# A change to a kernel

A Trainium2 kernel in raw Bass. Each change is traced through the code before it is run; then its result is given, and at the end why.

## The inputs

From the reference program:

~~~python
D_MODEL = 1024
BATCH = 1
SEQ = 512
DEPTH = 1
DEC_BATCH = 1
DEC_SEQ = 64
PAST_LEN = 512
CHUNK = 64
SSM_WIDTH = D_MODEL
SSM_GROUP = 16
SSM_GROUPS = SSM_WIDTH // SSM_GROUP
SSM_STATE = 64
N_HEADS = 16
HEAD_DIM = 64
N_KV_HEADS = 4
Q_PER_KV = N_HEADS // N_KV_HEADS
ATT_WIDTH = N_HEADS * HEAD_DIM
KV_WIDTH = N_KV_HEADS * HEAD_DIM
WINDOW = 128
WIN_CHUNKS = WINDOW // CHUNK
N_MEM = 256
X_HEADS = 4
X_HEAD_DIM = D_MODEL // X_HEADS
X_WIDTH = X_HEADS * X_HEAD_DIM
D_FF = 4 * D_MODEL
EPS = 1e-6
NEG_INF = -1e30
OFF_Q = SSM_WIDTH
OFF_K = OFF_Q + ATT_WIDTH
OFF_V = OFF_K + KV_WIDTH
OFF_GS = OFF_V + KV_WIDTH
OFF_GA = OFF_GS + D_MODEL
IN_WIDTH = OFF_GA + D_MODEL
kernel_name = "hybrid_s5_swa_streaming_step"
~~~

The reference program's inputs, by name, type and shape:

~~~text
x_prompt: float32 [1, 512, 1024]
x_sample: float32 [1, 64, 1024]
mem_prompt: float32 [1, 256, 1024]
cache_win_k: float32 [1, 1, 128, 4, 64]
cache_win_v: float32 [1, 1, 128, 4, 64]
state_ssm_re: float32 [1, 1, 64, 64]
state_ssm_im: float32 [1, 1, 64, 64]
cache_mem_k: float32 [1, 1, 256, 4, 256]
cache_mem_v: float32 [1, 1, 256, 4, 256]
norm_mix_pre: float32 [1, 1024]
norm_mix_post: float32 [1, 1024]
w_in: float32 [1, 1024, 4608]
ssm_a_re: float32 [1, 64, 64]
ssm_a_im: float32 [1, 64, 64]
ssm_log_dt: float32 [1, 64]
ssm_b_re: float32 [1, 64, 64, 16]
ssm_b_im: float32 [1, 64, 64, 16]
ssm_c_re: float32 [1, 64, 16, 64]
ssm_c_im: float32 [1, 64, 16, 64]
ssm_d: float32 [1, 1024]
w_glu: float32 [1, 1024, 1024]
attn_sinks: float32 [1, 16]
p_ssm: float32 [1, 1024, 1024]
p_att: float32 [1, 1024, 1024]
w_out: float32 [1, 1024, 1024]
norm_x_pre: float32 [1, 1024]
norm_x_post: float32 [1, 1024]
norm_mem: float32 [1, 1024]
w_xq: float32 [1, 1024, 1024]
w_xk: float32 [1, 1024, 1024]
w_xv: float32 [1, 1024, 1024]
w_xo: float32 [1, 1024, 1024]
norm_ff_pre: float32 [1, 1024]
norm_ff_post: float32 [1, 1024]
w_ff1: float32 [1, 1024, 4096]
w_ff2: float32 [1, 4096, 1024]
~~~

## The kernel

This version passes the check below. Parts that the changes do not touch are left out, as marked.

~~~python
import math
from contextlib import ExitStack
import concourse.bass as bass
from concourse import mybir
F32 = mybir.dt.float32
F32R = mybir.dt.float32r
I32 = mybir.dt.int32
ACT = mybir.ActivationFunctionType
ALU = mybir.AluOpType
AX = mybir.AxisListType
P = 128
D = 1024
KT = D // P
TP, TS = 512, 64
TT = TP + TS
# ... lines 16 to 20 left out
KV = NKV * HD
PAIRS = 32
SB = 4
NB = TT // SB
NBP = TP // SB
PB = 4
MAGIC = 1.5 * 2.0 ** 23
TWO_PI = 2 * math.pi
C1 = 6.28125
C2 = 0.0019350051879882812
C3 = TWO_PI - C1 - C2
T_Z, T_PATT, T_GLU, T_PSSM, T_WOUT = 0, 36, 44, 52, 60
T_XK, T_XV, T_XQ, T_XO, T_FF = 68, 76, 84, 92, 100
# ... lines 34 to 41 stand in the diff
class Chain:
    def __init__(self, eng, sem):
        self.eng, self.sem, self.base, self.k, self.i, self.per = eng, sem, 0, 0, None, 0
# ... lines 45 to 48 left out
    def enter(self, i, first, per):
        self.base += self.k - first * per
        self.k, self.i, self.per, self.first = 0, i, per, first
    def leave(self, end):
        assert self.k == self.per, (self.k, self.per)
        self.base += end * self.per
        self.k, self.i = 0, None
def build(nc, a):
    ds = bass.ds
    ctx = ExitStack()
    with ctx:
# ... lines 60 to 70 left out
        ident = at(0, "ident", [P, P])
        ones = at(512, "ones", [P, P])
        gains = at(1024, "gains", [P, 64])
        eps = at(1280, "eps", [P, 1])
        halfpi = at(1312, "halfpi", [P, 1])
        sink = at(1344, "sink", [P, 8])
        cidx = at(1376, "cidx", [P, NB])
        cmask = at(1952, "cmask", [P, NB])
        fin = at(2528, "fin", [P, 2, PAIRS, 2])
        init = at(3040, "init", [P, 2, PAIRS])
# ... lines 81 to 96 left out
        sq = at(N0, "sq", [P, 2, TT])
        raw = at(N0 + 2 * TT * 4, "raw", [P, 2, TT])
# ... lines 99 to 110 left out
        def nxt(name, shape, dt=F32):
            n = 4
            for s in shape[1:]:
                n *= s
            r = at(off[0], name, shape, dt)
            off[0] += (n + 31) // 32 * 32
            return r
# ... lines 118 to 139 stand in the diff
        npwi = at(N0 + 4 * TT * 4 + 1024, "npwi", [P, 5, PAIRS])
        thl = at(N0 + 4 * TT * 4 + 1664, "thl", [P, 3, PAIRS])
        earg = raw
# ... lines 143 to 146 left out
        vp = nxt("vp", [P, 9, KV])
        bias = nxt("bias", [P, 8, 192])
# ... lines 149 to 156 left out
        kout = nxt("kout", [P, 2, KV])
        fout = nxt("fout", [PAIRS, 4, P])
# ... lines 159 to 162 left out
        bH = at(S0, "bH", [P, KT, TT], F32R)
        bL = at(S0 + KT * TT * 4, "bL", [P, KT, TT], F32R)
# ... lines 165 to 183 left out
        gp = ctx.enter_context(nc.psum_tensor("gp", [P, 4, 512], F32))
        sp_ = ctx.enter_context(nc.psum_tensor("sp", [P, 4, 512], F32))
        x_copy = nc.dram_tensor("x_scratch", (P, KT * TT), F32).ap()
# ... lines 187 to 192 stand in the diff
        x_spilled = sem("x_spilled")
        x_back = sem("x_back")
        v_read = sem("v_read")
# ... lines 196 to 208 left out
        state_stored = sem("state_stored")
# ... lines 210 to 213 left out
        evac_act = sem("evac_act")
        evac_dve = sem("evac_dve")
        in_h = sem("in_h")
        in_l = sem("in_l")
        raw_ready = sem("raw_ready")
# ... lines 219 to 247 left out
        tab_ps = sem("tab_ps")
        xtab_cp = sem("xtab_cp")
        toep_cp = sem("toep_cp")
# ... lines 251 to 257 stand in the diff
        y_evac = sem("y_evac")
        gelu_done = sem("gelu_done")
        fin_ps = sem("fin_ps")
        fin_cp = sem("fin_cp")
        va_ps = sem("va_ps")
        va_cp = sem("va_cp")
# ... lines 264 to 320 left out
        def _(sp):
# ... lines 322 to 325 left out
            for i, (t0, n) in enumerate(tok):
                src = a["x_prompt"][0, t0:t0 + n, :] if i < 4 else a["x_sample"][0]
# ... lines 328 to 333 left out
            for i, name in enumerate(("ssm_a_re", "ssm_a_im", None, "state_ssm_re", "state_ssm_im")):
                if name:
                    src = a[name][0] if len(a[name].shape) == 3 else a[name][0, 0]
# ... lines 337 to 353 left out
            for t0, name in ((T_PATT, "p_att"), (T_GLU, "w_glu"), (T_PSSM, "p_ssm"), (T_WOUT, "w_out"), (T_XK, "w_xk"),
                             (T_XV, "w_xv"), (T_XQ, "w_xq"), (T_XO, "w_xo")):
                for j in range(8):
                    load_w(t0 + j, j % 2, w_of[name][:, :, j * P:(j + 1) * P])
                    if t0 == T_PATT and j >= 3:
                        load_gate = j - 3
                        if load_gate == 0:
# ... lines 361 to 363 left out
                            sp.wait_ge(y_ps, 8)
# ... lines 365 to 390 left out
            for h in range(2):
# ... lines 392 to 394 left out
                sp.dma_start(a["y_sample"][0][:, c], yst[0:TS, 4, c]).then_inc(stored, 16)
            sp.wait_ge(stored, 16 * 6)
            sp.wait_ge(state_stored, 16 * 8)
            sp.wait_ge(mem_stored, 16 * 2)
        @block.gpsimd
        def _(pool):
# ... lines 401 to 405 left out
            seq(g.tensor_scalar(cmask[:], cidx[:], 1.0, 0.0, ALU.min, ALU.add))
            seq(g.memset(ident[:], 0.0))
            g.affine_select(out=ident[:], in_=ident[:], compare_op=ALU.not_equal, fill=1.0, base=0,
# ... lines 409 to 415 stand in the diff
            def phase_args(m):
                sh = [P, PB, NB]
                th = bk(thl[:, 0, ds(PB * m, PB)], sh)
                tl = bk(thl[:, 1, ds(PB * m, PB)], sh)
                ci = cidx[:].unsqueeze(1).broadcast_to(sh)
                e0 = earg[:, 0].rearrange("p (j c) -> p j c", j=PB)
                e1 = earg[:, 1].rearrange("p (j c) -> p j c", j=PB)
# ... lines 423 to 427 left out
                g.tensor_tensor(e0, e0, e1, ALU.add).then_inc(earg_ready, 1)
            def in_table(m):
                pool.wait_ge(tab_ps, m)
                sh = [P, PB, SB, 16]
                for c, (f0, f1, op) in enumerate(((0, 1, ALU.subtract), (1, 0, ALU.add))):
                    for i, (f, b) in enumerate(((f0, 0), (f1, 1))):
                        fa = fb[:, f, :, ds(PB * m, PB)].rearrange("p s j -> p j s").unsqueeze(3).broadcast_to(sh)
                        ba = btab[:, b, :, ds(PB * m, PB)].rearrange("p k j -> p j k").unsqueeze(2).broadcast_to(sh)
                        last = g.tensor_tensor(prod[:, i, :, 0:SB, :], fa, ba, ALU.mult)
# ... lines 437 to 448 stand in the diff
                    for i, (f, b) in enumerate((f0, f1)):
                        fa = f[:, :, ds(PB * m, PB)].rearrange("p s j -> p j s").unsqueeze(3).broadcast_to(sh)
                        ca = ctab[:, b, ds(PB * m, PB), :].unsqueeze(2).broadcast_to(sh)
                        last = g.tensor_tensor(prod[:, i], fa, ca, ALU.mult)
# ... lines 453 to 458 left out
                last.then_inc(tab_ready, 1)
                pool.wait_ge(tab_ready, m + 1)
# ... lines 461 to 476 stand in the diff
            pool.wait_ge(in_h, KT)
            phase_args(0)
            for m in range(PAIRS // PB):
# ... lines 480 to 487 stand in the diff
                    phase_args(m + 1)
            pool.wait_ge(gemm_done, T_PATT)
            for j in range(2):
                r = slice(64 * j, 64 * j + 64)
# ... lines 492 to 494 left out
            for half in range(2):
                there = slice(64 - 64 * half, 128 - 64 * half)
                g.tensor_copy(kx[64 * half:64 * half + 64], z[there, 16:18, :]).then_inc(kx_ready, 1)
                pool.wait_ge(kx_ready, half + 1)
            pool.wait_ge(va_cp, 6)
            for half in range(2):
                there = slice(64 - 64 * half, 128 - 64 * half)
                g.tensor_copy(ksx[64 * half:64 * half + 64], ks[there]).then_inc(kx_ready, 1)
                pool.wait_ge(kx_ready, half + 3)
            def sum_squares(n):
                for k in range(1, KT):
                    pool.wait_ge(sq_ready, SQUARES[n] + k + 1)
                    g.tensor_tensor(acc[:], acc[:], sq[:, k % 2], ALU.add).then_inc(sq_used, 1)
# ... lines 508 to 511 left out
            for k in range(KT):
                pool.wait_ge(x_part, k + 1)
                g.tensor_tensor(x[:, k, :], x[:, k, :], raw[:, k % 2, :], ALU.add).then_inc(x_done, 1)
# ... lines 515 to 518 left out
        def _(act):
            seq = Chain(act, act_seq)
            s_ = nc.scalar
            def split_h(t, j):
                w, s = j % 2, j % 4
                act.wait_ge(w_loaded[w], 8 * (t - w) + 16)
                if not isinstance(t, int) or t >= 4:
                    act.wait_ge(gemm_done, t - 3)
                s_.activation(wH[s][:], wraw[w][:], ACT.Copy).then_inc(wh_done, 1)
            def result(j):
                return gp[:, 2 * (j % 2):2 * (j % 2) + 2, 0:HT]
# ... lines 530 to 540 left out
            def row_h(i):
                t0, n = tok[i]
# ... lines 543 to 546 left out
                last.then_inc(xh_done, 1) if i < 4 else last.then_inc(in_h, KT)
# ... lines 548 to 550 left out
            s_.activation(gains[:], sp_[:, 3, 0:64], ACT.Copy).then_inc(g_cp, 1)
# ... lines 552 to 559 left out
            def square(n, src, k):
                if k == 0:
                    if n > 1:
                        act.wait_ge(sum_ps, n - 1)
                    s_.activation(acc[:], src, ACT.Square).then_inc(sq_ready, 1)
                else:
                    if k > 2:
                        act.wait_ge(sq_used, ADDS[n] + k - 2)
                    s_.activation(sq[:, k % 2], src, ACT.Square).then_inc(sq_ready, 1)
            def square_for_pe(src, k):
                if k >= 2:
                    act.wait_ge(x4_used, k - 1)
                s_.activation(sq[:, k % 2], src, ACT.Square).then_inc(sq_ready, 1)
# ... lines 573 to 576 left out
            def keep_rstd(n, i):
                act.wait_ge(rstd_ps, n)
                s_.activation(halves(rs[:]), sp_[:, 0:2, 0:HT], ACT.Copy).then_inc(rs_ready, 1)
            def cut_x(gain, k):
                s_.activation(aH[:, k, :], x[:, k, :], ACT.Copy, scale=gains[:, 8 * gain + k:8 * gain + k + 1]).then_inc(in_h, 1)
            n_raw = [0]
            def cut_h(dst, src):
                n_raw[0] += 1
                act.wait_ge(raw_ready, n_raw[0])
                s_.activation(dst, src, ACT.Copy).then_inc(in_h, 1)
            def evac_z(t, j):
                act.wait_ge(gemm_done, t + 1)
                if 8 <= t < 16:
                    q = q4[:, (t - 8) // 2, :, (t % 2) * CH:(t % 2 + 1) * CH]
# ... lines 591 to 596 stand in the diff
                split_h(t + AHEAD, t + AHEAD)
                if t == 0:
                    act.wait_ge(st_ps, 1)
                    s_.activation(dz[:, 0:5, :], sp_[:, 3, 0:160].rearrange("p (i r) -> p i r", i=5), ACT.Copy).then_inc(st_cp, 1)
                if t == 1:
                    act.wait_ge(st_ps, 2)
                    for c in range(2):
                        for q in range(2):
                            src = sp_[0:64, 2 * c + q, :].rearrange("p (r g k) -> p g r k", g=2, k=16)
# ... lines 606 to 610 left out
                if t == 2:
                    act.wait_ge(st_ps, 3)
                    s_.activation(btab[:].rearrange("p c k r -> p c (k r)"), sp_[:, 0:2, :], ACT.Copy).then_inc(st_cp, 1)
# ... lines 614 to 617 left out
                    s_.activation(dz[:, 12], dz[:, 9], ACT.Sin, scale=-0.5, bias=halfpi[:, 0:1]).then_inc(disc_a, 1)
                evac_z(t, t)
                for i in {3: (0, 1), 4: (2, 3), 5: (4,)}.get(t, ()):
                    t0, n = tok[i]
                    for kh in range(2):
                        act.wait_ge(xt_ps, 2 * i + kh + 1)
                        src = sp_[:, (2 * i + kh) % 4, :].rearrange("p (k c) -> p k c", k=4)[:, :, 0:n]
# ... lines 625 to 646 stand in the diff
                    act.wait_ge(gate_stored[j % 2], 8 * (n - j % 2))
# ... lines 648 to 668 stand in the diff
            with nc.allow_non_contiguous_dma(reason="16 sinks, once"):
                for j in range(2):
                    for par in range(2):
                        src = a["attn_sinks"][0].rearrange("(r j p) -> j p r", j=2, p=2)[j, par]
                        act.dma_start(sink[64 * j:64 * j + 64, 4 * par:4 * par + 4],
                                      src.partition_broadcast(64)).then_inc(sink_loaded, 16)
            for i in range(5):
                act.wait_ge(va_ps, i + 1)
                n = 2 if i < 4 else 1
                rows_ = P if i < 4 else TS
                s_.activation(vp[0:rows_, 2 * i:2 * i + n, :],
                              gp[0:rows_, i % 4, 0:n * KV].rearrange("p (i c) -> p i c", i=n), ACT.Copy).then_inc(va_cp, 1)
            act.wait_ge(va_ps, 6)
            s_.activation(kout[:, 0, :], gp[:, 1, 0:KV], ACT.Copy)
            s_.activation(kout[0:TS, 1, :], gp[0:TS, 1, KV:2 * KV], ACT.Copy)
# ... lines 684 to 690 stand in the diff
            act.dma_start(a["win_k_sample"][0, 0, 64:128].rearrange(flat), kout[0:TS, 1, :]).then_inc(state_stored, 16)
            act.dma_start(a["win_v_prompt"][0, 0].rearrange(flat), vp[:, 6, :]).then_inc(state_stored, 16)
            act.dma_start(a["win_v_sample"][0, 0, 64:128].rearrange(flat), vp[0:TS, 8, :]).then_inc(state_stored, 16)
            for i, name in enumerate(("ssm_re_prompt", "ssm_im_prompt", "ssm_re_sample", "ssm_im_sample")):
                act.dma_start(a[name][0, 0].rearrange("(r g) p -> r (g p)", g=2), fout[:, i, :]).then_inc(state_stored, 16)
            def soften(n, b, c0):
                act.wait_ge(m_ready, n + 1)
                for i in range(8):
                    last = s_.activation(sc[b][:, i, c0:192], sc[b][:, i, c0:192], ACT.Exp, bias=negm[:, b, i:i + 1],
                                         accum_out=den[:, b, i:i + 1])
# ... lines 701 to 707 left out
            def band_step(n, b, wide=True, before=True, c0=0):
                for h in range(2):
                    if wide:
                        act.wait_ge(pt_ps, 2 * n + h + 1)
                        s_.activation(pta[b][:, 4 * h:4 * h + 4, :],
                                      sp_[:, 0, :].rearrange("p (i c) -> p i c", i=4), ACT.Copy).then_inc(pta_cp, 1)
                    if h == 0 and before:
                        turned(n - 1)
                if c0 is not None:
                    soften(n + 1, 1 - b, c0)
            soften(0, 0, 128)
            band_step(0, 0, wide=False, before=False, c0=64)
            band_step(1, 1)
            with act.Fori(1, 3) as i:
                for b in range(2):
                    band_step(2 * i + b, b)
# ... lines 724 to 728 left out
            act.wait_ge(state_stored, 16 * 8)
            for k in range(KT):
                s_.activation(aH[:, k, :].rearrange("p (n q) -> p n q", q=CH), att_slab(k), ACT.Copy).then_inc(in_h, 1)
# ... lines 732 to 736 left out
            for j in range(8):
                split_h(T_PATT + j + AHEAD, j + AHEAD)
                if j == 0:
                    gate_sig(0)
                    act.wait_ge(y_evac, 9)
# ... lines 742 to 748 stand in the diff
                split_h(T_GLU + j + AHEAD, j + AHEAD)
                act.wait_ge(gemm_done, T_GLU + j + 1)
                s_.activation(halves(raw[:, j % 2]), result(j), ACT.Sigmoid).then_inc(evac_act, 1)
                cut_h(aH[:, j, :], sq[:, j % 2])
# ... lines 753 to 772 left out
            for j in range(8):
# ... lines 774 to 776 left out
                s_.activation(halves(o[:, j, :]), result(j), ACT.Copy).then_inc(evac_act, 1)
                act.wait_ge(evac_act, ACT_BEFORE[T_WOUT] + j + 1)
# ... lines 779 to 784 left out
            def evac_mem(t, j):
# ... lines 786 to 788 left out
                dst = mkT[:, j, :] if t < T_XV else mvT[:, j % 2, :]
                s_.activation(dst, gp[:, 2 * (j % 2), 0:NMEM], ACT.Copy).then_inc(evac_act, 1)
# ... lines 791 to 802 left out
            for i in range(4):
                act.wait_ge(smk_ps, i + 1)
                s_.activation(smkT[:, 2 * i:2 * i + 2, :],
                              sp_[:, 2 + i % 2, :].rearrange("p (k c) -> p k c", k=2), ACT.Copy).then_inc(smk_cp, 1)
# ... lines 807 to 821 left out
            def cross_out(i):
                t0, n = tok[i]
# ... lines 824 to 878 left out
        def _(dve):
            seq = Chain(dve, dve_seq)
            v = nc.vector
            def split_l(t, j):
                w, s = j % 2, j % 4
                dve.wait_ge(wh_done, t + 1)
                v.tensor_tensor(wL[s][:], wraw[w][:], wH[s][:], ALU.subtract).then_inc(wl_done, 1)
            def result(j):
                return gp[:, 2 * (j % 2):2 * (j % 2) + 2, 0:HT]
# ... lines 888 to 890 left out
            def cut_l(dst, src, h):
                n_in[0] += 1
                dve.wait_ge(in_h, n_in[0])
                v.tensor_tensor(dst, src, h, ALU.subtract).then_inc(in_l, 1)
# ... lines 895 to 904 left out
            def row_l(i):
                t0, n = tok[i]
# ... lines 907 to 967 left out
            for t in range(8):
# ... lines 969 to 1010 left out
                if t == 4:
# ... lines 1012 to 1032 left out
                    tt(d(21), pw[:, 0, 4, :], init[:, 1], ALU.mult)
                    tt(d(22), pw[:, 1, 4, :], init[:, 0], ALU.mult)
                    v.tensor_tensor(a4init[:, 1], d(21), d(22), ALU.add).then_inc(coef_ready, 1)
                    dve.wait_ge(st_ps, 3)
# ... lines 1037 to 1061 stand in the diff
                for i, c in ((0, 0), (2, 1)):
# ... lines 1063 to 1122 stand in the diff
                for j in range(2):
                    head = 4 * (i % 4) + 2 * j + i // 4
                    r = slice(64 * j, 64 * j + 64)
                    last = v.tensor_scalar(bias[r, i, :], dist[r, :], -2.0 ** (-8.0 * (head + 1) / 16), None, ALU.mult)
# ... lines 1127 to 1173 left out
            band_step(8, 0, ahead=False)
            dve.wait_ge(state_stored, 16 * 8)
            for k in range(KT):
# ... lines 1177 to 1183 stand in the diff
            for j in range(8):
# ... lines 1185 to 1191 stand in the diff
                dve.wait_ge(gsig_ready, 8 + j + 1)
                dve.wait_ge(gemm_done, T_PSSM + j + 1)
                v.tensor_tensor(halves(sq[:, j % 2]), result(j), halves(gsig[:, j % 2]), ALU.mult).then_inc(evac_dve, 1)
                dve.wait_ge(evac_dve, 8 + j + 1)
                dve.wait_ge(in_l, n_in[0])
                v.tensor_tensor(raw[:, j % 2], sq[:, j % 2], m1[:, j, :], ALU.add).then_inc(raw_ready, 1)
# ... lines 1198 to 1216 left out
            def kv_out(i):
                dve.wait_ge(kvt_ps, i + 1)
                dst = mk if i < 8 else mv
# ... lines 1220 to 1235 left out
            for j in range(8):
# ... lines 1237 to 1239 left out
                v.tensor_tensor(halves(xq[:, j, :]), result(j), halves(rs[:]), ALU.mult).then_inc(evac_dve, 1)
            def cross_max(i):
# ... lines 1242 to 1247 left out
                ps = gp[0:n, 2 * (i % 2):2 * (i % 2) + 2, :].rearrange("p b (h c) -> p b h c", h=2)
# ... lines 1249 to 1260 left out
            for i in range(5):
# ... lines 1262 to 1265 left out
                t0, n = tok[i]
# ... lines 1267 to 1305 left out
        def _(pe):
            mm = nc.tensor.matmul
            tr = nc.tensor.transpose
# ... lines 1309 to 1352 left out
            def z_slab(t, j, ready=None):
                free = None if isinstance(t, int) and t < 2 else (evac_act, t - 1)
                gemm(t, j, aH, aL, free, ready, ((0, 256), (256, 320)) if isinstance(t, int) and 8 <= t < 16 else ((0, HT), (HT, HT)))
            for t in range(8):
# ... lines 1357 to 1377 left out
                for i in {3: (0, 1), 4: (2, 3), 5: (4,)}.get(t, ()):
# ... lines 1379 to 1381 left out
                    for kh in range(2):
                        if i >= 2:
                            pe.wait_ge(xt_cp, 2 * i + kh - 3)
                        for k in range(4):
# ... lines 1386 to 1433 stand in the diff
                    pe.wait_ge(s_read, n)
                for kv in range(4):
                    for par in range(2):
                        r = slice(64 * par, 64 * par + 64)
# ... lines 1438 to 1441 left out
            def k_keys(n, c0):
                c = slice(CH * n - 2 * CH + c0, CH * n + CH)
# ... lines 1444 to 1462 stand in the diff
                    pe.wait_ge(va_cp, i // 2 - 3)
                n = P if i < 8 else TS
                for h in range(2):
                    last = tr(gp[0:n, (i // 2) % 4, (i % 2) * KV + h * P:(i % 2) * KV + (h + 1) * P],
                              z[:, 18 + h, CH * i:CH * i + n], ident[:])
                if i % 2 or i == 8:
                    last.then_inc(va_ps, 1)
            pe.wait_ge(cache_loaded, 32)
            pe.wait_ge(va_cp, 3)
            for h in range(2):
                tr(gp[:, 1, h * P:(h + 1) * P], z[:, 16 + h, TP - P:TP], ident[:])
                tr(gp[0:TS, 1, KV + h * P:KV + (h + 1) * P], z[:, 16 + h, TP:TT], ident[:])
                last = tr(gp[:, 2, h * P:(h + 1) * P], ck[:, h * P:(h + 1) * P], ident[:])
# ... lines 1476 to 1485 stand in the diff
                if not isinstance(n, int) or n >= 1:
                    pe.wait_ge(att_done, n)
                else:
                    pe.wait_ge(va_cp, 7)
# ... lines 1490 to 1492 left out
            def band_step(n, b, wide, narrow, v_wide, v_narrow, scores):
# ... lines 1494 to 1517 left out
                if narrow:
                    pe.wait_ge(ptb_cp, 2 if isinstance(n, int) and n == 0 else 2 * n)
# ... lines 1520 to 1528 left out
            def v_pair(n):
                return lambda c: vp[:, ds(n, 1), c].rearrange("p o c -> p (o c)")
            def v_one(n):
                return lambda c: vp[0:64, ds(n, 1), c].rearrange("p o c -> p (o c)")
            band_scores(1, 1, 64, k_keys(1, 64))
            pe.wait_ge(y_evac, 9)
            band_step(0, 0, False, True, None, v_one(0), lambda: band_scores(2, 0, 0, k_keys(2, 0)))
            band_step(1, 1, True, False, v_pair(0), None, lambda: band_scores(3, 1, 0, k_keys(3, 0)))
            for n in range(2, 6):
                band_step(n, n % 2, True, True, v_pair(n - 2), v_one(n),
                          lambda: band_scores(n + 2, n % 2, 0, k_keys(n + 2, 0)))
# ... lines 1540 to 1564 left out
            def kv_turn(i):
                pe.wait_ge(evac_act, ACT_BEFORE[T_XK] + i + 1)
                if i >= 2:
                    pe.wait_ge(kvt_cp, i - 1)
                src = mkT[:, i, :] if i < 8 else mvT[:, i % 2, :]
# ... lines 1570 to 1596 left out
            def cross_scores(i):
                t0, n = tok[i]
# ... lines 1599 to 1693 left out
            for k in range(KT):
# ... lines 1695 to 1697 left out
                for i, (t0, n) in enumerate(tok):
                    dst = gp[0:n, 2 * (k % 2) + i // 4, (i % 4) * P:(i % 4 + 1) * P]
# ... lines 1700 to 1726 left out
~~~

## The check

Each version is built for the chip and then run in the instruction-level simulator with its race detector on. The run must end, and the outputs must be finite and agree with the reference within bounds. A version can fail by a data race, a semaphore race, a deadlock, NaN or inf, wrong values, a read of memory that it has not written, or a refusal by the build. The simulator fills memory that was never written with NaN and refuses most reads of bytes that still belong to an earlier tile. The race detector takes semaphore waits and drains, with what follows from them, as order. Queue order serves between TensorE's matmuls and transposes, except in the row-tile case below; on another engine it does not order a compute instruction's write after an earlier compute instruction's read, whatever the distance. It also counts as data races, when nothing orders them, two engines on one PSUM bank and 32-partition quadrant, reads included; two matmuls from different row tiles of one tiling mode into one bank and quadrant; and two Pool instructions in which different Q7 cores both read or both write the same 16 partitions, the cores being counted from each operand's start partition. A wait on an engine's compute instruction covers its earlier compute instructions. Most reads of SBUF or PSUM bytes last written under another tensor's name are refused, padding included.

## Change 1, to the kernel above

~~~diff
--- before.py
+++ after.py
@@ -34,8 +34,7 @@
 QUARTERS = 4
 T_END = T_FF + 16 * QUARTERS
 AHEAD = 3
-SSM_SLABS = {m: list(range(12 + 4 * m, 16 + 4 * m)) for m in range(-1, 5)}
-SSM_SLABS[5], SSM_SLABS[6] = [32, 33], [34, 35]
+SSM_SLABS = {m: list(range(12 + 3 * m, 15 + 3 * m)) for m in range(8)}
 G_MIX_PRE, G_MIX_POST, G_X_PRE, G_X_POST, G_MEM, G_FF_PRE, G_FF_POST, G_D = range(8)
 VEC_ROWS = ("norm_mix_pre", "norm_mix_post", "norm_x_pre", "norm_x_post", "norm_mem", "norm_ff_pre", "norm_ff_post",
             "ssm_d")
@@ -118,22 +117,23 @@
         btab = nxt("btab", [P, 2, 16, PAIRS])
         ctab = nxt("ctab", [P, 2, PAIRS, 16])
         pw = nxt("pw", [P, 2, 5, PAIRS])
-        xm = nxt("xm", [P, 2, PB, SB, 32])
+        xm = nxt("xm", [P, 2, SB, PB, 32])
         zm = [nxt("zm0", [P, 2, PB, SB + 1, 32])]
         dz = at(off[0], "dz", [P, 32, PAIRS])
-        xt = nxt("xt", [P, 2, PB, P])
-        toep = [nxt("toep0", [P, PB, P])]
+        xt = nxt("xt", [P, 2, SB, P])
+        toep = [nxt("toep0", [P, P])]
         rho = [nxt("rho0", [P, PB, NB])]
         prod = nxt("prod", [P, 2, PB, SB + 1, 16])
         braw = at(off[0], "braw", [PAIRS, 2, P, 16])
         rot = nxt("rot", [P, 4, PB, NB])
         hs = nxt("hs", [P, 2, PB, NB + 1])
-        ub, er, ei = ([nxt(f"{n}0", [P, PB, NB])] for n in ("ub", "er", "ei"))
+        er, ei = ([nxt(f"{n}0", [P, PB, NB])] for n in ("er", "ei"))
         assert off[0] <= S0 + 52700, off[0] - S0
         off[0] = X0
         zm.append(nxt("zm1", [P, 2, PB, SB + 1, 32]))
-        toep.append(nxt("toep1", [P, PB, P]))
-        for n, l in (("rho", rho), ("ub", ub), ("er", er), ("ei", ei)):
+        zm.append(nxt("zm2", [P, 2, PB, SB + 1, 32]))
+        toep.append(nxt("toep1", [P, P]))
+        for n, l in (("rho", rho), ("er", er), ("ei", ei)):
             l.append(nxt(f"{n}1", [P, PB, NB]))
         assert off[0] <= A0
         fb = at(N0 + 4 * TT * 4, "fb", [P, 2, SB, PAIRS])
@@ -187,6 +187,11 @@
         gates = nc.dram_tensor("gates_scratch", (16, P, TT), F32).ap()
         def att_slab(k):
             return q4[:, k // 2, :, (k % 2) * CH:(k % 2 + 1) * CH]
+        Y0, T0 = 2 * NB, 3 * NB
+        v_slot = [sp_[:, :, c * NB:(c + 1) * NB] for c in range(2)]
+        y_slot = sp_[:, :, Y0:Y0 + NB]
+        def by_time(ap):
+            return ap.rearrange("p (s c) -> p c s", s=SB)
         def sem(name):
             return ctx.enter_context(nc.semaphore(name))
         x_loaded = [sem(f"x_loaded{i}") for i in range(5)]
@@ -251,7 +256,6 @@
         earg_ready = sem("earg_ready")
         trig_ready = sem("trig_ready")
         e_ready = sem("e_ready")
-        u_built = sem("u_built")
         v_ps = sem("v_ps")
         h_ready = sem("h_ready")
         y_ps = sem("y_ps")
@@ -409,7 +413,6 @@
                             pattern=[[-1, P]], channel_multiplier=1).then_inc(const_ready, 1)
             g.memset(xm[:], 0.0)
             g.memset(zm[0][:], 0.0)
-            g.memset(toep[0][:], 0.0)
             seq(g.memset(fin[:], 0.0))
             def bk(ap, shape):
                 return ap.unsqueeze(len(ap.shape)).broadcast_to(shape)
@@ -437,12 +440,12 @@
                     seq(last)
                     for h in range(2):
                         r = slice(64 * h, 64 * h + 64)
-                        seq(g.tensor_tensor(xm[r, c, :, :, 16 * h:16 * h + 16], prod[r, 0, :, 0:SB, :],
+                        seq(g.tensor_tensor(xm[r, c, :, :, 16 * h:16 * h + 16].rearrange("p s j k -> p j s k"), prod[r, 0, :, 0:SB, :],
                                             prod[r, 1, :, 0:SB, :], op))
             def out_table(m):
-                if m >= 2:
-                    pool.wait_ge(y_ps, m - 1)
-                zb = zm[m % 2]
+                if m >= 3:
+                    pool.wait_ge(y_ps, m - 2)
+                zb = zm[m % 3]
                 sh = [P, PB, SB + 1, 16]
                 sets = (((pw[:, 0], 0), (pw[:, 1], 1), ALU.subtract), ((npwi[:], 0), (pw[:, 0], 1), ALU.subtract))
                 for c, (f0, f1, op) in enumerate(sets):
@@ -461,16 +464,10 @@
             def e_table(m):
                 if m >= 2:
                     pool.wait_ge(h_ready, m - 1)
-                eim, erm = ei[m % 2], er[m % 2]
                 pool.wait_ge(trig_ready, m + 1)
                 e0 = earg[:, 0].rearrange("p (j c) -> p j c", j=PB)
                 e1 = earg[:, 1].rearrange("p (j c) -> p j c", j=PB)
-                g.tensor_tensor(eim[:], e0, e1, ALU.mult)
-                seq(g.tensor_tensor(erm[:], e0, e0, ALU.mult))
-                g.tensor_scalar(eim[:], eim[:], 2.0, 0.0, ALU.mult, ALU.add)
-                g.tensor_scalar(erm[:], erm[:], -2.0, 1.0, ALU.mult, ALU.add)
-                g.tensor_tensor(rho[m % 2][:], bk(thl[:, 2, ds(PB * m, PB)], [P, PB, NB]),
-                                cmask[:].unsqueeze(1).broadcast_to([P, PB, NB]), ALU.mult).then_inc(e_ready, 1)
+                g.tensor_tensor(ei[m % 2][:], e0, e1, ALU.mult).then_inc(e_ready, 1)
                 pool.wait_ge(e_ready, m + 1)
             pool.wait_ge(coef_ready, 1)
             pool.wait_ge(st_cp, 3)
@@ -480,8 +477,8 @@
                 in_table(m)
                 if m == 1:
                     pool.wait_ge(x_spilled, 16)
-                    g.memset(toep[1][:], 0.0)
-                    seq(g.memset(zm[1][:], 0.0))
+                    g.memset(zm[1][:], 0.0)
+                    seq(g.memset(zm[2][:], 0.0))
                 out_table(m)
                 e_table(m)
                 if m < 7:
@@ -591,6 +588,9 @@
                     for h, (n0, n) in enumerate(((0, 4), (4, 5))):
                         last = s_.activation(q[:, n0:n0 + n], gp[:, 2 * (j % 2) + h, 0:n * CH].rearrange("p (n q) -> p n q", q=CH), ACT.Copy)
                     last.then_inc(evac_act, 1)
+                elif t < 8:
+                    s_.activation(z[:, t, :].rearrange("p (s h c) -> p h c s", s=SB, h=2),
+                                  result(j).rearrange("p h (c s) -> p h c s", s=SB), ACT.Copy).then_inc(evac_act, 1)
                 else:
                     s_.activation(halves(z[:, t, :]), result(j), ACT.Copy).then_inc(evac_act, 1)
             for t in range(8):
@@ -625,22 +625,18 @@
                         s_.activation(x[:, 4 * kh:4 * kh + 4, t0:t0 + n], src, ACT.Copy).then_inc(xt_cp, 1)
             def trig(m):
                 act.wait_ge(earg_ready, m + 1)
+                if m >= 2:
+                    act.wait_ge(h_ready, m - 1)
+                for j in range(PB):
+                    s_.activation(rho[m % 2][:, j, :], cmask[:], ACT.Copy, scale=thl[:, 2, PB * m + j:PB * m + j + 1])
                 seq(s_.activation(earg[:, 1], earg[:, 0], ACT.Abs))
+                s_.activation(er[m % 2][:].rearrange("p j c -> p (j c)"), earg[:, 1], ACT.Sin, scale=-TWO_PI, bias=halfpi[:, 0:1])
                 s_.activation(earg[:, 1], earg[:, 1], ACT.Sin, scale=-math.pi, bias=halfpi[:, 0:1])
                 s_.activation(earg[:, 0], earg[:, 0], ACT.Sin, scale=math.pi).then_inc(trig_ready, 1)
             trig(0)
-            def u_build(m, b):
-                if not isinstance(m, int) or m >= 1:
-                    act.wait_ge(v_ps, m)
-                act.wait_ge(evac_act, 8)
-                for j in range(PB):
-                    src = z[32 * j:32 * j + 32, ds(m, 1), :].rearrange("p o (c s) -> p (o s) c", s=SB)
-                    for s in range(SB):
-                        last = s_.activation(ub[b][32 * s:32 * s + 32, j, :], src[:, s], ACT.Copy)
-                last.then_inc(u_built, 1)
             def xt_copy(m):
                 act.wait_ge(tab_ps, m + 1)
-                s_.activation(xt[:].rearrange("p c j q -> p c (j q)"), sp_[:, 0:2, :], ACT.Copy).then_inc(xtab_cp, 1)
+                s_.activation(xt[:].rearrange("p c (a s) q -> p (c a) (s q)", a=2), sp_[:, :, 0:2 * P], ACT.Copy).then_inc(xtab_cp, 1)
             def evac_gate(t, j, n):
                 act.wait_ge(gemm_done, t + 1)
                 if not isinstance(n, int) or n >= 2:
@@ -648,21 +644,27 @@
                 s_.activation(halves(sq[:, j % 2]), result(j), ACT.Copy).then_inc(evac_act, 1)
                 act.wait_ge(evac_act, t + 1)
                 act.dma_start(gates[ds(n, 1)].rearrange("o p c -> p (o c)"), sq[:, j % 2]).then_inc(gate_stored[j % 2], 16)
-            def ssm_step(m, slabs, spill):
-                for i, t in enumerate(slabs):
+            def z_out(t):
+                if t < 20:
+                    evac_z(t, t)
+                else:
+                    evac_gate(t, t, t - 20)
+            def ssm_step(m):
+                for i, t in enumerate(SSM_SLABS[m]):
                     split_h(t + AHEAD, t + AHEAD)
-                    if i == 0:
-                        u_build(m + 1, (m + 1) % 2)
-                    if i == len(slabs) - 1 and m < 6:
-                        trig(m + 2)
-                    if spill:
-                        evac_gate(t, t, t - 20)
-                    else:
-                        evac_z(t, t)
-                    if i == len(slabs) // 2 - 1:
+                    z_out(t)
+                    if i == 1 and m < 7:
                         xt_copy(m + 1)
-            for m in range(-1, 7):
-                ssm_step(m, SSM_SLABS[m], m >= 2)
+                if m < 6:
+                    trig(m + 2)
+            for t in range(8, 12):
+                split_h(t + AHEAD, t + AHEAD)
+                z_out(t)
+                if t == 9:
+                    xt_copy(0)
+            trig(1)
+            for m in range(8):
+                ssm_step(m)
             act.wait_ge(tab_ps, 8)
             act.dma_start(cv[:], a["cache_win_v"][0, 0].rearrange("w h d -> w (h d)")).then_inc(cache_loaded, 16)
             act.dma_start(ck[:], a["cache_win_k"][0, 0].rearrange("w h d -> w (h d)")).then_inc(cache_loaded, 16)
@@ -684,7 +686,7 @@
             s_.activation(ks[:, :, 0:128], gp[:, 2, 0:256].rearrange("p (h c) -> p h c", h=2), ACT.Copy)
             s_.activation(ks[:, :, 128:192], z[:, 16:18, TP:TT], ACT.Copy).then_inc(va_cp, 1)
             act.wait_ge(va_ps, 7)
-            s_.activation(fout[:], sp_[0:PAIRS, 3, :].rearrange("p (i c) -> p i c", i=4), ACT.Copy).then_inc(va_cp, 1)
+            s_.activation(fout[:].rearrange("p (b i) c -> p b (i c)", b=2), sp_[0:PAIRS, 0:2, 0:2 * P], ACT.Copy).then_inc(va_cp, 1)
             act.wait_ge(va_cp, 7)
             flat = "w h d -> w (h d)"
             act.dma_start(a["win_k_prompt"][0, 0].rearrange(flat), kout[:, 0, :]).then_inc(state_stored, 16)
@@ -742,7 +744,7 @@
                     for k in range(KT):
                         s_.activation(z[:, k, :], z[:, k, :], ACT.Gelu_apprx_tanh).then_inc(gelu_done, 1)
                     act.wait_ge(gelu_done, 8)
-                s_.activation(bH[:, j, :], z[:, j, :], ACT.Copy).then_inc(in_h, 1)
+                s_.activation(bH[:, j, :].rearrange("p (c s) -> p c s", s=SB), by_time(z[:, j, :]), ACT.Copy).then_inc(in_h, 1)
                 if j:
                     gate_sig(j)
             for j in range(8):
@@ -1037,25 +1039,21 @@
                     v.memset(hs[:, :, :, 0:1], 0.0).then_inc(y_evac, 1)
             def b4(ap, m):
                 return ap[:, ds(PB * m, PB)].unsqueeze(2)
-            def toep_out(m, b):
+            def toep_out(m):
                 dve.wait_ge(tab_ps, m + 1)
-                ps = sp_[0:32, 2, :].rearrange("p (j c) -> p j c", j=PB)
-                for s in range(SB):
-                    last = v.tensor_copy(toep[b][32 * s:32 * s + 32, :, 32 * s:P], ps[:, :, 0:P - 32 * s])
-                last.then_inc(toep_cp, 1)
-            def turn_in(m, b):
+                if m >= 2:
+                    dve.wait_ge(y_ps, m - 1)
+                v.tensor_copy(toep[m % 2][:].rearrange("p (b c) -> p b c", b=2), sp_[:, 0:2, T0:T0 + 64]).then_inc(toep_cp, 1)
+            def turn_in(m):
                 dve.wait_ge(v_ps, m + 1)
                 dve.wait_ge(e_ready, m + 1)
-                sh = "p j c -> p (j c)"
-                vr = sp_[:, 0:2, 0:2 * NB]
-                vi = sp_[:, 2:4, 0:2 * NB]
-                e_r = er[b][:].rearrange(sh).rearrange("p (b c) -> p b c", b=2)
-                e_i = ei[b][:].rearrange(sh).rearrange("p (b c) -> p b c", b=2)
-                r = [rot[:, i].rearrange(sh).rearrange("p (b c) -> p b c", b=2) for i in range(4)]
+                vr, vi = v_slot
+                e_r, e_i = er[m % 2][:], ei[m % 2][:]
+                r = [rot[:, i] for i in range(4)]
                 v.tensor_tensor(r[0], vr, e_r, ALU.mult)
-                v.tensor_tensor(r[1], vi, e_i, ALU.mult)
+                v.scalar_tensor_tensor(r[1], vi, 2.0, e_i, ALU.mult, ALU.mult)
                 v.tensor_tensor(r[2], vi, e_r, ALU.mult)
-                v.tensor_tensor(r[3], vr, e_i, ALU.mult).then_inc(v_read, 1)
+                v.scalar_tensor_tensor(r[3], vr, 2.0, e_i, ALU.mult, ALU.mult).then_inc(v_read, 1)
                 dve.wait_ge(v_read, m + 1)
                 v.tensor_tensor(r[0], r[0], r[1], ALU.add)
                 seq(v.tensor_tensor(r[2], r[2], r[3], ALU.subtract))
@@ -1063,60 +1061,45 @@
                     w = rot[:, i, :, NBP:NBP + 1]
                     last = v.tensor_tensor(w, w, b4(a4init[:, c], m), ALU.add)
                 seq(last)
-            def scan_and_turn(m, b):
+            def scan_and_turn(m):
+                b = m % 2
                 sh = "p j c -> p (j c)"
                 v.tensor_tensor_scan(rot[:, 1].rearrange(sh), rho[b][:].rearrange(sh), rot[:, 0].rearrange(sh), 0.0,
                                      ALU.mult, ALU.add)
                 seq(v.tensor_tensor_scan(rot[:, 3].rearrange(sh), rho[b][:].rearrange(sh), rot[:, 2].rearrange(sh), 0.0,
                                          ALU.mult, ALU.add))
                 v.tensor_tensor(rot[:, 0], rot[:, 1], er[b][:], ALU.mult)
-                seq(v.tensor_tensor(rot[:, 2], rot[:, 3], ei[b][:], ALU.mult))
+                seq(v.scalar_tensor_tensor(rot[:, 2], rot[:, 3], 2.0, ei[b][:], ALU.mult, ALU.mult))
+                if m:
+                    dve.wait_ge(y_ps, m)
                 v.tensor_tensor(hs[:, 0, :, 1:NB + 1], rot[:, 0], rot[:, 2], ALU.subtract)
-                v.tensor_tensor(rot[:, 1], rot[:, 1], ei[b][:], ALU.mult)
+                v.scalar_tensor_tensor(rot[:, 1], rot[:, 1], 2.0, ei[b][:], ALU.mult, ALU.mult)
                 seq(v.tensor_tensor(rot[:, 3], rot[:, 3], er[b][:], ALU.mult))
                 seq(v.tensor_tensor(hs[:, 1, :, 1:NB + 1], rot[:, 1], rot[:, 3], ALU.add))
-                v.tensor_copy(fin[:, :, ds(PB * m, PB), 0:1], hs[:, :, :, NBP:NBP + 1])
-                seq(v.tensor_copy(fin[:, :, ds(PB * m, PB), 1:2], hs[:, :, :, NB:NB + 1]))
-                v.tensor_copy(hs[:, :, :, NBP:NBP + 1], init[:, :, ds(PB * m, PB)].unsqueeze(3)).then_inc(h_ready, 1)
+                v.tensor_copy(fin[:, :, PB * m:PB * m + PB, 0:1], hs[:, :, :, NBP:NBP + 1])
+                seq(v.tensor_copy(fin[:, :, PB * m:PB * m + PB, 1:2], hs[:, :, :, NB:NB + 1]))
+                v.tensor_copy(hs[:, :, :, NBP:NBP + 1], init[:, :, PB * m:PB * m + PB].unsqueeze(3)).then_inc(h_ready, 1)
             def y_out(m):
                 dve.wait_ge(y_ps, m + 1)
-                for j in range(PB):
-                    r = slice(32 * j, 32 * j + 32)
-                    zu = z[r, ds(m, 1), :].rearrange("p o (c s) -> p (o s) c", s=SB)
-                    for s in range(SB):
-                        last = v.scalar_tensor_tensor(zu[:, s], zu[:, s], gains[r, ds(8 * G_D + m, 1)],
-                                                      sp_[32 * s:32 * s + 32, j // 2, (j % 2) * NB:(j % 2 + 1) * NB],
-                                                      ALU.mult, ALU.add)
-                last.then_inc(y_evac, 1)
-            def ssm_step(m, b, slabs):
-                short = len(slabs) == 2
-                for j in range(4):
-                    if not short:
-                        split_l(slabs[j] + AHEAD, j + AHEAD)
-                    elif j >= 2:
-                        split_l(slabs[j - 2] + AHEAD, slabs[j - 2] + AHEAD)
-                    if j == 0:
-                        turn_in(m, b)
-                    if j == 1:
-                        scan_and_turn(m, b)
-                    if j == 2:
-                        toep_out(m + 1, 1 - b)
-                    if j == 3:
-                        y_out(m)
+                u = z[:, m, :].rearrange("p (s c) -> p s c", s=SB)
+                v.scalar_tensor_tensor(u, u, gains[:, 8 * G_D + m:8 * G_D + m + 1], y_slot, ALU.mult, ALU.add).then_inc(y_evac, 1)
+            def ssm_step(m):
+                t0 = SSM_SLABS[m][0] + AHEAD
+                turn_in(m)
+                split_l(t0, t0)
+                scan_and_turn(m)
+                if m:
+                    y_out(m - 1)
+                split_l(t0 + 1, t0 + 1)
+                if m < 7:
+                    toep_out(m + 1)
+                split_l(t0 + 2, t0 + 2)
             for t in range(8, 12):
                 split_l(t + AHEAD, t + AHEAD)
                 if t == 10:
-                    toep_out(0, 0)
-            with dve.Fori(0, 2) as i:
-                seq.enter(i, 0, 2 * 7)
-                for b in range(2):
-                    m = 2 * i + b
-                    ssm_step(m, b, [12 + 4 * m + j for j in range(4)])
-            seq.leave(2)
-            for m in range(4, 7):
-                ssm_step(m, m % 2, SSM_SLABS[m])
-            turn_in(7, 1)
-            scan_and_turn(7, 1)
+                    toep_out(0)
+            for m in range(8):
+                ssm_step(m)
             dve.wait_ge(dist_ready, 1)
             seq(v.scalar_tensor_tensor(dist[:], dist[:], -1.0, dist[:], ALU.mult, ALU.max))
             for i in range(8):
@@ -1177,7 +1160,8 @@
                 cut_l(aL[:, k, :].rearrange("p (n q) -> p n q", q=CH), att_slab(k), aH[:, k, :].rearrange("p (n q) -> p n q", q=CH))
             for j in range(8):
                 split_l(T_PATT + j + AHEAD, j + AHEAD)
-                cut_l(bL[:, j, :], z[:, j, :], bH[:, j, :])
+                natural = "p (c s) -> p c s"
+                cut_l(bL[:, j, :].rearrange(natural, s=SB), by_time(z[:, j, :]), bH[:, j, :].rearrange(natural, s=SB))
                 dve.wait_ge(gsig_ready, j + 1)
                 dve.wait_ge(gemm_done, T_PATT + j + 1)
                 v.tensor_tensor(halves(m1[:, j, :]), result(j), halves(gsig[:, j % 2]), ALU.mult).then_inc(evac_dve, 1)
@@ -1185,7 +1169,8 @@
                 split_l(T_GLU + j + AHEAD, j + AHEAD)
                 dve.wait_ge(evac_act, ACT_BEFORE[T_GLU] + j + 1)
                 dve.wait_ge(in_l, n_in[0])
-                v.tensor_tensor(sq[:, j % 2], raw[:, j % 2], z[:, j, :], ALU.mult).then_inc(raw_ready, 1)
+                v.tensor_tensor(sq[:, j % 2].rearrange(natural, s=SB), raw[:, j % 2].rearrange(natural, s=SB), by_time(z[:, j, :]),
+                                ALU.mult).then_inc(raw_ready, 1)
                 cut_l(aL[:, j, :], sq[:, j % 2], aH[:, j, :])
             for j in range(8):
                 split_l(T_PSSM + j + AHEAD, j + AHEAD)
@@ -1386,48 +1371,58 @@
                             c = (4 * kh + k) * P
                             last = tr(sp_[:, (2 * i + kh) % 4, k * P:k * P + n], xin[0:n, i, c:c + P], ident[0:n, 0:n])
                         last.then_inc(xt_ps, 1)
-            def table(m, b, first=False):
+            def table(m):
                 pe.wait_ge(tab_ready, m + 1)
-                if first:
+                if m == 0:
                     pe.wait_ge(xt_cp, 10)
                 else:
                     pe.wait_ge(v_read, m)
+                    pe.wait_ge(toep_cp, m)
                 for c in range(2):
-                    for j in range(PB):
-                        tr(sp_[:, c, j * P:(j + 1) * P], xm[:, c, j].rearrange("p s k -> p (s k)"), ident[:])
-                for j in range(PB):
+                    for q in range(SB):
+                        i = SB * c + q
+                        tr(sp_[:, i // 2, (i % 2) * P:(i % 2 + 1) * P], xm[:, c, q].rearrange("p j k -> p (j k)"), ident[:])
+                for h in range(2):
                     for c in range(2):
-                        last = mm(sp_[0:32, 2, j * P:(j + 1) * P], xm[:, c, j, SB - 1, :],
-                                  zm[b][:, c, j, 0:SB, :].rearrange("p s k -> p (s k)"), start=(c == 0), stop=(c == 1))
+                        for j in range(PB):
+                            last = mm(sp_[32 * j:32 * j + 32, h, T0:T0 + 64], xm[:, c, SB - 1, j, :],
+                                      zm[m % 3][:, c, j, 2 * h:2 * h + 2, :].rearrange("p s k -> p (s k)"),
+                                      start=(c == 0), stop=(c == 1), tile_position=(0, 32 * j))
                 last.then_inc(tab_ps, 1)
-            def inputs(m, b):
+            def inputs(m):
                 pe.wait_ge(xtab_cp, m + 1)
+                pe.wait_ge(evac_act, 8)
+                for c in range(2):
+                    for q in range(SB):
+                        for j in range(PB):
+                            r = slice(32 * j, 32 * j + 32)
+                            last = mm(sp_[:, j, c * NB:(c + 1) * NB], xt[r, c, q, :], z[r, m, q * NB:(q + 1) * NB],
+                                      start=(q == 0), stop=(q == SB - 1), tile_position=(32 * j, 0))
+                last.then_inc(v_ps, 1)
+            def outputs(m):
+                pe.wait_ge(h_ready, m + 1)
                 pe.wait_ge(toep_cp, m + 1)
-                pe.wait_ge(u_built, m + 1)
-                for c in (1, 0):
-                    if c == 0:
-                        pe.wait_ge(y_evac, m + 1)
-                    for j in range(PB):
-                        last = mm(sp_[:, 2 * c + j // 2, (j % 2) * NB:(j % 2 + 1) * NB], xt[:, c, j, :], ub[b][:, j, :],
-                                  start=True, stop=True)
-                last.then_inc(v_ps, 1)
-            def outputs(m, b, last_one=False):
-                pe.wait_ge(h_ready, m + 1)
-                if not last_one:
-                    pe.wait_ge(xtab_cp, m + 2)
-                for j in range(PB):
-                    dst = sp_[:, j // 2, (j % 2) * NB:(j % 2 + 1) * NB]
+                pe.wait_ge(y_evac, m + 1)
+                def y(q, j):
+                    return sp_[32 * j:32 * j + 32, q, Y0:Y0 + NB]
+                for q in range(SB):
                     for c in range(2):
-                        mm(dst, zm[b][:, c, j, 1:SB + 1, :].rearrange("p s k -> p (s k)"), hs[:, c, j, 0:NB],
-                           start=(c == 0), stop=False)
-                    last = mm(dst, toep[b][:, j, :], ub[b][:, j, :], start=False, stop=True)
+                        for j in range(PB):
+                            mm(y(q, j), zm[m % 3][:, c, j, q + 1, :], hs[:, c, j, 0:NB], start=(c == 0), stop=False,
+                               tile_position=(0, 32 * j))
+                for q in range(SB):
+                    for n in range(q + 1):
+                        for j in range(PB):
+                            r = slice(32 * j, 32 * j + 32)
+                            last = mm(y(q, j), toep[m % 2][r, 32 * n:32 * n + 32], z[r, m, (q - n) * NB:(q - n + 1) * NB],
+                                      start=False, stop=(n == q), tile_position=(32 * j, 32 * j))
                 last.then_inc(y_ps, 1)
             z_slab(8, 0)
             z_slab(9, 1)
-            table(0, 0, first=True)
+            table(0)
             z_slab(10, 2)
             z_slab(11, 3)
-            inputs(0, 0)
+            inputs(0)
             def band_scores(n, b, c0, keys):
                 pe.wait_ge(kx_ready, 4 if n == 8 else 2)
                 if n >= 1:
@@ -1444,19 +1439,19 @@
                 return lambda kv, par: (z[:, 16 + kv // 2, c] if kv % 2 == par else kx[:, kv // 2, c])
             def sample_keys(kv, par):
                 return (ks if kv % 2 == par else ksx)[:, kv // 2, :]
-            def ssm_step(m, b, slabs):
-                half = len(slabs) // 2
-                j0 = slabs[0] if isinstance(slabs[0], int) else 0
-                for j in range(half):
-                    z_slab(slabs[j], j0 + j)
-                table(m + 1, 1 - b)
-                z_slab(slabs[half], j0 + half)
-                outputs(m, b)
-                if half == 2:
-                    z_slab(slabs[3], 3)
-                inputs(m + 1, 1 - b)
-            for m in range(7):
-                ssm_step(m, m % 2, SSM_SLABS[m])
+            def ssm_step(m):
+                a, b, c = SSM_SLABS[m]
+                z_slab(a, a)
+                if m:
+                    outputs(m - 1)
+                z_slab(b, b)
+                if m < 7:
+                    table(m + 1)
+                z_slab(c, c)
+                if m < 7:
+                    inputs(m + 1)
+            for m in range(8):
+                ssm_step(m)
             pe.wait_ge(evac_act, T_PATT)
             for i in range(9):
                 if i % 2 == 0 and i >= 8:
@@ -1476,10 +1471,10 @@
             last.then_inc(va_ps, 1)
             pe.wait_ge(va_cp, 6)
             band_scores(0, 0, 128, k_keys(0, 128))
-            outputs(7, 1, last_one=True)
+            outputs(7)
             for w in range(2):
                 for c in range(2):
-                    last = tr(sp_[0:PAIRS, 3, (2 * w + c) * P:(2 * w + c + 1) * P], fin[:, c, :, w], ident[:])
+                    last = tr(sp_[0:PAIRS, w, c * P:(c + 1) * P], fin[:, c, :, w], ident[:])
             last.then_inc(va_ps, 1)
             def turn_out(n, b):
                 pe.wait_ge(o_cp, n + 1)
~~~

### Trace

Step 1. Inventory, in diff order.
- `SSM_SLABS`: eight steps of three slabs, 12+3m to 14+3m.
- Buffers: `xm`/`xt` become time-major, `toep` shrinks to [P, P], `ub` goes, `zm2` is added at X0.
- `Y0`, `T0`, `v_slot`, `y_slot`: `sp_` columns for v, y and the table.
- `u_built` is removed.
- Pool: the `toep` memsets go, `xm` is written permuted, `zm` has three slots, `e_table` writes only `ei`.
- ACT: z slabs 0..7 are evacuated time-major, `trig` writes `rho` and `er`, `xt_copy` reads four banks, the step order changes, and the `fout` source moves to banks 0,1.
- ACT/DVE: cut and GLU products read z through `by_time`.
- DVE: `toep_out`, `turn_in`, `scan_and_turn`, `y_out` and the step are rewritten.
- PE: `table`, `inputs`, `outputs` use tile positions; `outputs(m-1)` moves into step m; `fin` transposes go to banks 0,1.

Step 2. Space. NB = 576/4 = 144. In each `sp_` bank v takes columns 0..287 and y 288..431, and in banks 0,1 the table takes 432..495, inside 512. At X0: 2 × 5120 (`zm1`, `zm2`) + 512 + 3 × 2304 = 17664 bytes. If x fills X0 to A0 with 8·576·4 = 18432, that fits; those offsets are left out.

Step 3. Does z keep its meaning? `"p (s h c) -> p h c s"` puts token h·288+4c+s at s·144+72h+c. The block index is 72h+c, so column s·NB+block is right. `by_time` inverts it. The GLU product views `raw` and `sq` naturally as (c s). Layouts agree.

Step 4. Table algebra. The transpose of `xm[:, c, q]` gives rows 32j+k, so `xt[r, c, q, :]` is 32×128, matched with `z[r, m, q*NB:...]`. The lag matrix for n lands at `toep[r, 32n:32n+32]` through banks h = n//2. `y(q, j)` sums lags n ≤ q against time q-n. The old shifted Toeplitz copy encoded the same product. `e_i` lost its factor 2, and each use multiplies by 2.0; cos(2πe) replaces 1-2sin²(πe). Values hold.

Step 5. Accumulation and tiling. `inputs` sends row tile j to bank j, so row tiles never share a bank. Its c=0 group closes before c=1 starts. `outputs` starts each bank q × quadrant j once, at c=0, and the 32×32 row tile j writes only quadrant j. The page "PSUM — Partial Sum Buffer" in the Trainium skill says a start clears that bank and the written quadrants; no open group is cut here. Closed.

Step 6. Who touches `sp_` banks at once? That same Trainium skill page states that two engines on one bank and quadrant collide even when both only read and the columns are disjoint. All four banks are now shared, so each pair needs a wait.

Step 7. `xt_copy` against `toep_out`, for the first table. ACT at t=9 runs `xt_copy(0)` after `wait_ge(tab_ps, 1)`. DVE at t=10 first runs `split_l(13)`, waiting `wh_done` 14. ACT issues `split_h(13)` at t=10, after `xt_copy(0)`. A wait on it covers the copy, so `toep_out(0)` is ordered.

Step 8. Same pair in step m=0. ACT at i=1 runs `split_h(16)`, `z_out(13)`, `xt_copy(1)`, waiting `tab_ps` 2 and reading `sp_[:, :, 0:2 * P]`, banks 0..3. DVE has t0=15: `split_l(16)` waits `wh_done` 17, which is `split_h(16)`, issued before `xt_copy(1)`. Then `toep_out(1)` waits `tab_ps` 2 and reads `sp_[:, 0:2, T0:T0 + 64]`, banks 0,1, all quadrants. `split_l(17)`, which would cover the copy, comes after. In the other direction `xt_copy` waits nothing from `toep_cp`. The two reads are both released by `tab_ps` 2 and nothing orders them. Before the change they used banks 0,1 and bank 2. In m=3, `split_l(25)` and `xt_copy(4)` stand the same way; in m=6, `split_l(34)` and `xt_copy(7)`.

Step 9. `outputs(m-1)` against `turn_in(m)`. At m=1, PE does `inputs(1)`, `z_slab(15)`, `outputs(0)`, which waits `h_ready` 1, `toep_cp` 1, `y_evac` 1. DVE meets those in `scan_and_turn(0)`, `toep_out(0)` and the early memset. `turn_in(1)` comes later, reading v in banks 0..3 after `v_ps` 2. The weights of slab 15 were split in DVE step 0, so slab 15 does not cover it either. `outputs` writes banks 0..3 with no wait on `v_read` 2. A second unordered pair.

Step 10. `table(m+1)` against `y_out(m-1)`. At m=1, `table(2)` waits `tab_ready` 3, `v_read` 2 and `toep_cp` 2. `y_out(0)` follows `turn_in(1)` and `scan_and_turn(1)` on DVE, and its `y_evac` 2 is awaited only by `outputs(1)` in PE step 2. So transposes into banks 0..3 can meet the `y_slot` read. The Pool chain behind `tab_ready` does not wait for this read. A third.

Step 11. `trig(1)` writes `rho[1]` and `er[1]` at X0. It waits `earg_ready` 2, raised by `phase_args(1)` during Pool's m=0, ahead of `pool.wait_ge(x_spilled, 16)`. Whether another wait covers the spill's reading of x lies in left-out lines; it stays open.

Step 12. Deadlock. DVE `scan_and_turn(1)` waits `y_ps` 1; PE `outputs(0)` needs `h_ready` 1 and slab 15, both available from DVE step 0. ACT `trig(2)` waits `h_ready` 1. Pool's `out_table(3)` waits `y_ps` 1. `y_evac` begins at 1, and `outputs(7)` needs 8, given by `y_out(6)` in step 7. The call of `y_out(7)` is in left-out lines. No cycle appears.

Step 13. Operands. `scalar_tensor_tensor` with `vr` or `y_slot` has one PSUM input, the other in SBUF. Explicit tile positions match the start partitions of operands and outputs. No build refusal is visible.

Step 14. Weighing. Values, space and progress hold on the printed lines. Bank ordering does not: step 8's pair is the earliest met, then steps 9 and 10, each lacking order by semaphores whatever the timing. The forecast is a data race report, a PSUM bank conflict between ACT's `xt_copy(1)` and DVE's `toep_out(1)` or between PE and DVE shortly after.

Verdict before the run: it fails with a data race (chance of passing: 5 in 100).

### Result

The version failed with a data race.

~~~text
PsumBankConflict: PSUM bank conflict (core 0): PE WRITE(sp) and the earlier DVE READ(sp) both use PSUM bank 4, partitions 0-31, and nothing orders them: the earlier instruction is DVE instruction #156 and engine PE is only synchronized with DVE instructions through #153.
Prior Instruction I-2775 : DVE TensorCopy wait:S[tab_ps]>=1 out=[dt.float32@toep0_set:[[128, 128], [1, 128]]] in=[dt.float32@sp_set+432:[[2048, 128], [512, 2], [1, 64]]]  update:S[toep_cp]++1
Current Instruction I-4918 :  PE Matmult wait:S[evac_act]>=8 out=[dt.float32@sp_set:[[2048, 128], [1, 144]]] in=[dt.float32@z_set:[[11520, 32], [1, 144]], dt.float32@xt_set:[[1024, 32], [1, 128]]] start_tensor_calc=True stop_tensor_calc=False tile_size=(32, 128) tile_position=(0, 0) 
~~~

## Trying a fix

`inputs(0)` writes v into bank 4, which is `sp_` bank 0, after waiting only `xtab_cp` 1 and `evac_act` 8. `toep_out(0)`, DVE #156, reads columns 432 onward there; PE knows DVE only through #153. The change dropped the `toep_cp` wait from `inputs`; restore it. The shared banks need further order. `toep_out` must follow `xt_copy` (step 8), `outputs(m)` needs `v_read` m+2 (step 9), and `table(m)` needs `y_evac` m (step 10). The `fin` transposes and `fout` copy meet `y_out(7)` in banks 0,1; they go to bank 3, and the wait on `y_evac` 9 ahead of them separates them. In `trig`, the `er` Sin reads `earg[:, 1]` before an unguarded overwrite, and `trig(1)` writes X0 without a printed spill wait, likely unsafe (step 11).

~~~diff
--- before.py
+++ after.py
@@ -626,4 +626,6 @@
             def trig(m):
                 act.wait_ge(earg_ready, m + 1)
+                if m == 1:
+                    act.wait_ge(x_spilled, 16)
                 if m >= 2:
                     act.wait_ge(h_ready, m - 1)
@@ -631,5 +633,5 @@
                     s_.activation(rho[m % 2][:, j, :], cmask[:], ACT.Copy, scale=thl[:, 2, PB * m + j:PB * m + j + 1])
                 seq(s_.activation(earg[:, 1], earg[:, 0], ACT.Abs))
-                s_.activation(er[m % 2][:].rearrange("p j c -> p (j c)"), earg[:, 1], ACT.Sin, scale=-TWO_PI, bias=halfpi[:, 0:1])
+                seq(s_.activation(er[m % 2][:].rearrange("p j c -> p (j c)"), earg[:, 1], ACT.Sin, scale=-TWO_PI, bias=halfpi[:, 0:1]))
                 s_.activation(earg[:, 1], earg[:, 1], ACT.Sin, scale=-math.pi, bias=halfpi[:, 0:1])
                 s_.activation(earg[:, 0], earg[:, 0], ACT.Sin, scale=math.pi).then_inc(trig_ready, 1)
@@ -687,5 +689,5 @@
             s_.activation(ks[:, :, 128:192], z[:, 16:18, TP:TT], ACT.Copy).then_inc(va_cp, 1)
             act.wait_ge(va_ps, 7)
-            s_.activation(fout[:].rearrange("p (b i) c -> p b (i c)", b=2), sp_[0:PAIRS, 0:2, 0:2 * P], ACT.Copy).then_inc(va_cp, 1)
+            s_.activation(fout[:], sp_[0:PAIRS, 3, :].rearrange("p (i c) -> p i c", i=4), ACT.Copy).then_inc(va_cp, 1)
             act.wait_ge(va_cp, 7)
             flat = "w h d -> w (h d)"
@@ -1042,4 +1044,5 @@
             def toep_out(m):
                 dve.wait_ge(tab_ps, m + 1)
+                dve.wait_ge(xtab_cp, m + 1)
                 if m >= 2:
                     dve.wait_ge(y_ps, m - 1)
@@ -1378,4 +1381,5 @@
                 else:
                     pe.wait_ge(v_read, m)
+                    pe.wait_ge(y_evac, m)
                     pe.wait_ge(toep_cp, m)
                 for c in range(2):
@@ -1392,4 +1396,5 @@
             def inputs(m):
                 pe.wait_ge(xtab_cp, m + 1)
+                pe.wait_ge(toep_cp, m + 1)
                 pe.wait_ge(evac_act, 8)
                 for c in range(2):
@@ -1401,4 +1406,6 @@
                 last.then_inc(v_ps, 1)
             def outputs(m):
+                if m < 7:
+                    pe.wait_ge(v_read, m + 2)
                 pe.wait_ge(h_ready, m + 1)
                 pe.wait_ge(toep_cp, m + 1)
@@ -1473,8 +1480,4 @@
             band_scores(0, 0, 128, k_keys(0, 128))
             outputs(7)
-            for w in range(2):
-                for c in range(2):
-                    last = tr(sp_[0:PAIRS, w, c * P:(c + 1) * P], fin[:, c, :, w], ident[:])
-            last.then_inc(va_ps, 1)
             def turn_out(n, b):
                 pe.wait_ge(o_cp, n + 1)
@@ -1528,4 +1531,8 @@
             band_scores(1, 1, 64, k_keys(1, 64))
             pe.wait_ge(y_evac, 9)
+            for w in range(2):
+                for c in range(2):
+                    last = tr(sp_[0:PAIRS, 3, (2 * w + c) * P:(2 * w + c + 1) * P], fin[:, c, :, w], ident[:])
+            last.then_inc(va_ps, 1)
             band_step(0, 0, False, True, None, v_one(0), lambda: band_scores(2, 0, 0, k_keys(2, 0)))
             band_step(1, 1, True, False, v_pair(0), None, lambda: band_scores(3, 1, 0, k_keys(3, 0)))
~~~

Every printed pair on the `sp_` banks now has a wait between its engines. No cycle shows: `turn_in(m+1)` needs `inputs(m+1)` but not `outputs(m)`, and `y_out(m-2)` follows `outputs(m-2)`, both ahead of `table(m)`. Three risks rest on left-out lines: where `y_out(7)` stands, when the spill is issued, and what shares the moved buffers' bytes. The first fault could also hide another, so passing is only somewhat likelier than not. Chance of passing: 62 in 100.

The patched version passed the check.

The pass confirms the patch as a whole; it was not run on a chip. It cures the fault with real order, and gives up overlap of `outputs(m)` with `turn_in(m+1)` and the `fin` placement in banks 0,1. `xt_copy` could not simply wait on `toep_cp` instead: `toep_out(0)` follows `split_l(13)`, which needs `split_h(13)`, and ACT issues that only after `xt_copy(0)`, so table 0 would deadlock. The spill wait, whose absence the try calls likely unsafe, and the `fin` move rest in part on left-out lines. They and the added `seq` are not proven singly.

## Why change 1 failed

The deciding rule comes from the message and the Trainium skill's page "PSUM — Partial Sum Buffer": two engines on one bank and quadrant conflict even at disjoint columns. Before the change, `inputs` itself waited `toep_cp` m + 1 ahead of its first matmul. `xtab_cp` m + 1 is raised by ACT's `xt_copy(m)`, which has no wait that covers `toep_out(m)`, so it says nothing of that DVE read.

On a chip nothing forbids the overlap, and the page gives `PSUM_COLLISION` and wrong read data when it happens. How often the timing meets was not run.

The trace in hindsight. The forecast was right. It was reached by other pairs than the reported one. Step 6 gave the deciding bank rule, but no step tested `inputs` against the table copy, or noted its lost `toep_cp` wait. Step 14 is false: "step 8's pair is the earliest met". The reported pair belongs to table 0, before table 1 exists. The trace also missed two things that the try names: in `trig`, the `er` Sin reads `earg[:, 1]` and the next instruction overwrites it with no wait between them, and nothing printed orders the `fin` transposes in banks 0,1 after the read in `y_out(7)`, whose call is in left-out lines.

The pairs of steps 8, 9 and 10 stand in the code, and the patched version orders each: `toep_out` waits `xtab_cp` m + 1, `outputs` waits `v_read` m + 2 for m below 7, and `table` waits `y_evac` m. Step 11's doubt rests on left-out lines; the patched version adds a wait on `x_spilled` there, and its pass does not show whether that wait was needed. Step 12 also leaned on left-out lines for `y_out(7)`.

To carry over. When PSUM regions are repacked so that several readers share banks, list every engine's accesses to each bank and quadrant and check that any two from different engines, two reads included, are ordered by a wait, starting with waits the diff deletes.
